# A change to a kernel

A Trainium2 kernel in raw Bass. Each change is traced through the code before it is run; then its result is given, and at the end why.

## The inputs

From the reference program:

~~~python
D_MODEL = 1024
BATCH = 1
SEQ = 512
DEPTH = 1
CHUNK = 64
QBLK = 128
ATT_HEADS = 16
ATT_HEAD_DIM = 64
ATT_WIDTH = ATT_HEADS * ATT_HEAD_DIM
POOL_WINDOWS = (2, 4, 8, 16)
POOL_GROUPS = len(POOL_WINDOWS)
POOL_WIDTH = D_MODEL
POOL_GROUP_DIM = POOL_WIDTH // POOL_GROUPS
SSM_EXPAND = 2
SSM_INNER = SSM_EXPAND * D_MODEL
SSM_HEAD_DIM = 64
SSM_HEADS = SSM_INNER // SSM_HEAD_DIM
SSM_GROUPS = 4
SSM_HEADS_PER_GROUP = SSM_HEADS // SSM_GROUPS
SSM_STATE = 128
SSM_CONV = 4
SSM_CONV_DIM = SSM_INNER + 2 * SSM_GROUPS * SSM_STATE
N_BRANCHES = 3
N_EXPERTS = 16
N_EXPERT_GROUPS = 4
EXPERTS_PER_GROUP = N_EXPERTS // N_EXPERT_GROUPS
TOP_K = 2
EXPERT_DFF = 512
MOE_BLOCK = 256
DEEPNORM_ALPHA = (2 * DEPTH) ** 0.25
DEEPNORM_BETA = (8 * DEPTH) ** -0.25
LN_EPS = 1e-5
RMS_EPS = 1e-6
IN_SPLITS = (ATT_WIDTH, ATT_WIDTH, ATT_WIDTH, ATT_HEADS, POOL_WIDTH,
             SSM_INNER, SSM_CONV_DIM, SSM_HEADS, N_BRANCHES * D_MODEL)
IN_WIDTH = sum(IN_SPLITS)
DEPTH_2 = 2
def setup_inputs(seed=0):
    out = dict(first_inputs(seed))
    for name, value in second_inputs(seed + 1).items():
        if name != "x":
            out[name + "_2"] = value
    return out
def setup_inputs(seed=0):
    import zlib
    import numpy as np
    out = dict(_drawn_inputs(seed))
    spreads = {}
    factors = {'b_forget': 44.68,
     'pool_scale': 3.384,
     'conv_b': 8.0,
     'd_skip': 6.687,
     'ssm_norm_w': 3.836,
     'b_ada': 2.943,
     'ln_ffn_b': 2.697,
     'mla_q_norm_2': 8.0,
     'mla_kv_norm_2': 8.0,
     'ssm_log_dt_2': 61.976,
     'ssm_a_re_2': 64.0,
     'ssm_a_im_2': 55.736,
     'ssm_b_re_2': 64.0,
     'ssm_b_im_2': 64.0,
     'ssm_c_re_2': 64.0,
     'ssm_c_im_2': 64.0,
     'ssm_b_glu_2': 64.0,
     'mlp_b1_2': 8.0,
     'mlp_b2_2': 6.092,
     'mod_mix_b_2': 8.0,
     'mod_ffn_b_2': 5.072,
     'ln_mix_b_2': 3.735,
     'ln_ffn_b_2': 3.889}
    for name, (base, spread) in spreads.items():
        noise = np.random.default_rng([zlib.crc32(name.encode()), seed]).standard_normal(out[name].shape)
        drawn = base * np.exp(spread * noise) if base else spread * noise
        out[name] = __import__('jax').numpy.asarray(drawn.astype(out[name].dtype))
    for name, factor in factors.items():
        out[name] = (out[name] * factor).astype(out[name].dtype)
    return out
~~~

## The kernel

This version passes the check below. Parts that the changes do not touch are left out, as marked.

~~~python
from contextlib import ExitStack, contextmanager
import math
import concourse.bass as bass
from concourse import mybir
F32 = mybir.dt.float32
I32 = mybir.dt.int32
F32R = mybir.dt.float32r
ALU = mybir.AluOpType
ACT = mybir.ActivationFunctionType
AX = mybir.AxisListType
P = 128
D = 1024
KD = D // P
T = 512
TB = T // P
STRIP = 512
FT = STRIP // P
HALF = STRIP // 2
# ... lines 19 to 22 left out
KG = SSM_INNER // G_SSM // P
# ... lines 24 to 38 left out
NE, EG, DFF = 16, 4, 512
# ... lines 40 to 79 left out
class Steps:
    def __init__(self, eng, sem, base=0):
        self.eng, self.sem, self.base, self.n = eng, sem, base, 0
    def __call__(self, ins):
        ins.then_inc(self.sem, 1)
        self.n += 1
        self.eng.wait_ge(self.sem, self.base + self.n)
# ... lines 87 to 90 left out
    def after(self, n):
        self.eng.wait_ge(self.sem, self.base + n)
class Kernel:
    def __init__(self, nc, stack, ins):
        self.nc, self.stack, self.ins = nc, stack, ins
        self.finished = []
        self.qkv_loaded = [stack.enter_context(nc.semaphore(f"qkv_loaded{slot}")) for slot in range(2)]
# ... lines 98 to 103 stand in the diff
        self.small_loaded = stack.enter_context(nc.semaphore("small_loaded"))
        self.ps = stack.enter_context(nc.psum_tensor("banks", [P, 8, 512], F32))
    def sb(self, name, shape, dt=F32, stack=None):
        row = 4 * math.prod(shape[1:])
        return (stack or self.stack).enter_context(self.nc.sbuf_tensor(name, shape, dt, align_bytes=ALIGN if row >= ALIGN else 32))
    @contextmanager
    def stage(self, name, *sems, primed=()):
        with ExitStack() as stack:
            s = {x: stack.enter_context(self.nc.semaphore(f"{name}_{x}")) for x in sems}
            self.primed = [(s[x], primed.count(x)) for x in dict.fromkeys(primed)]
            with self.nc.Block() as block:
                yield block, s, lambda n, shape, dt=F32: self.sb(f"{name}_{n}", shape, dt, stack)
            self.finished = list(s.values())
# ... lines 117 to 121 left out
def constant_tiles(k):
# ... lines 123 to 135 left out
    k.token_x = k.nc.dram_tensor("token_x", (P, TB * D), F32, kind="Internal").ap()
# ... lines 137 to 144 left out
def opening_stage(k, plain, xt, xn, qkv):
# ... lines 146 to 151 left out
    QK, QS = 2, 4
    with k.stage("opening", "rows_zeroed", "first_rows", "rows_loaded", *(f"x_loaded{b}" for b in range(TB)), "pool_step", "consts_ready",
                 "first_turned", "params_turned", "params_copied", "block_turned", "x_copied", "summed", "mean_ready", "squared", "log_done",
                 "root_done", "scaled", "n_turned", "n_copied", "exp_done", "silu_step", "silu_done", *(f"strip{n}" for n in range(2 * STRIPS)),
                 "vec_step", "acc_done", "whole_done", "cols_summed", "mod_step", "forget_loaded", "w_high", "w_low", "h_act", "h_dve",
# ... lines 157 to 160 left out
        sq, q = sb("sq", [P, D]), sb("q", [P, QS, T])
# ... lines 162 to 164 left out
        spare = plain.rearrange("p v k t -> p (v k t)")
# ... lines 166 to 172 left out
        def load_rows(eng, names, sem):
            for name in names:
# ... lines 175 to 183 left out
                eng.dma_start(dst, a).then_inc(sem, 16)
        later_rows = [name for name in places if name not in FIRST_ROWS]
        @block.sync
        def _(sp):
            k.clear(sp)
            for b in range(TB):
                sp.dma_start(xt[:, b, :], k.ins["x"][0, b * P:(b + 1) * P, :]).then_inc(s[f"x_loaded{b}"], 16)
# ... lines 191 to 217 left out
        def _(pe):
            def turn_block(b):
                pe.wait_ge(s[f"x_loaded{b}"], 16)
# ... lines 221 to 274 left out
        def _(act):
# ... lines 276 to 291 left out
            for b in range(TB):
                act.wait_ge(s["mean_ready"], b + 1)
                if b >= 1:
                    act.wait_ge(s["squared"], b)
                act.activation(sq[:], xt[:, b, :], ACT.Square, bias=mean[:, b:b + 1], accum_out=var[:, b:b + 1]).then_inc(s["squared"], 1)
            act.wait_ge(s["squared"], TB)
            act.activation(rstd[:], var[:], ACT.Ln, scale=1.0 / D, bias=k.eps_ln[:]).then_inc(s["log_done"], 1)
            act.wait_ge(s["log_done"], 1)
            act.activation(rstd[:], rstd[:], ACT.Exp, scale=-0.5).then_inc(s["root_done"], 1)
# ... lines 301 to 327 left out
        def _(dve):
            step = Steps(dve, s["vec_step"])
# ... lines 330 to 369 left out
            for b in range(TB):
                dve.wait_ge(s[f"x_loaded{b}"], 16)
                step(dve.tensor_reduce(total[:, b:b + 1], xt[:, b, :], AX.X, ALU.add))
                dve.tensor_scalar(mean[:, b:b + 1], total[:, b:b + 1], -1.0 / D, None, ALU.mult).then_inc(s["mean_ready"], 1)
            silu(0, "c")
            dve.wait_ge(s["mean_ready"], TB)
            dve.wait_ge(s["root_done"], 1)
            for b in range(TB):
                dve.wait_ge(s["block_turned"], b + 1)
                dve.tensor_scalar(xt[:, b, :], xt[:, b, :], mean[:, b:b + 1], rstd[:, b:b + 1], ALU.add, ALU.mult).then_inc(s["scaled"], 1)
# ... lines 380 to 403 left out
class Halves:
    def __init__(self, k, stack):
        self.k = k
        self.raw_loaded = [stack.enter_context(k.nc.semaphore(f"half_loaded{slot}")) for slot in range(4)]
        self.high_done, self.low_done, self.half_used = (stack.enter_context(k.nc.semaphore(f"half_{x}")) for x in ("high", "low", "used"))
        w_in, o = k.ins["w_in"][0], D // HALF
        gate = lambda branch: [columns(w_in, GATE0 + branch * D + n * HALF, HALF) for n in range(o)]
# ... lines 411 to 421 left out
        self.parts, plain = shared(self.k, name, [P, 2, 2, KD, HALF], stack)
# ... lines 423 to 464 left out
    def load(self, sp, n, src, base=0):
# ... lines 466 to 541 left out
def scan_softmax(k, s, units, scores, p_tiles, pt_tiles, values, nmax, rsum, rinv):
# ... lines 543 to 574 left out
    def vector(dve, i):
# ... lines 576 to 585 left out
        def normalise(n):
            b = units[n][1]
            dve.wait_ge(s["exp_done"], 1 + base + n + 1)
            step(dve.reciprocal(rinv[:, n:n + 1], rsum[:, n:n + 1]))
            row = p_tiles[:, n % 3, 0:(b + 1) * P]
            dve.tensor_scalar(row, row, rinv[:, n:n + 1], None, ALU.mult).then_inc(s["probs_done"], 1)
# ... lines 592 to 619 left out
def attention_stage(k, o, scratch, parts, halves):
# ... lines 621 to 624 left out
    MOD_STRIPS, MOD_KD = MOD_HALVES // 2, KD // 2
    MOD_TILES = MOD_STRIPS * FT
    GROUP = 32
    mod_matrices = (k.ins["mod_mix_w_2"], k.ins["mod_ffn_w_2"])
    with k.stage("attention", "bias_loaded", "forget_step", "forget_act", "w_high", "w_low", "proj_done", "proj_copied", "v_turned", "v_copied",
# ... lines 630 to 643 left out
        mod_rows = sb("mod_rows", [MOD_STRIPS * GROUP, 2, HALF])
# ... lines 645 to 688 left out
        def _(pe):
# ... lines 690 to 708 left out
            def scores(i, b):
                n = (b + 1) * P
                if b == 0:
                    pe.wait_ge(s["proj_copied"], 3 * i + 2)
                for hh in range(2):
                    unit, rows = UNITS * i + 2 * b + hh, slice(hh * HD, (hh + 1) * HD)
                    if unit >= 4:
                        pe.wait_ge(s["exp_done"], unit - 3)
                    pe.matmul(ps[:, unit % 4, 0:n], qt[rows, i % 2, b * P:n], kt[rows, i % 2, 0:n], start=True, stop=False)
                for hh in range(2):
                    unit = UNITS * i + 2 * b + hh
                    pe.matmul(ps[:, unit % 4, b * P:n], eye[:], mask[:], start=False, stop=True).then_inc(s["scores_done"], 1)
# ... lines 721 to 862 left out
        def _(dve):
# ... lines 864 to 876 left out
            def normalise(i, b):
                n = (b + 1) * P
                for hh in range(2):
                    unit = UNITS * i + 2 * b + hh
                    at = unit % UNITS
                    dve.wait_ge(s["exp_done"], unit + 1)
                    dve.reciprocal(rinv[:, at:at + 1], rsum[:, at:at + 1]).then_inc(s["inv_done"], 1)
                for hh in range(2):
                    unit = UNITS * i + 2 * b + hh
                    at = unit % UNITS
                    dve.wait_ge(s["inv_done"], unit + 1)
                    row = p_tiles[:, unit % 4, 0:n]
                    dve.tensor_scalar(row, row, rinv[:, at:at + 1], None, ALU.mult).then_inc(s["probs_done"], 1)
# ... lines 890 to 952 left out
        tiles += ahead[:4] + [("gate", i, f) for f in range(KG)] + ahead[4:]
# ... lines 954 to 968 left out
def ssm_stage(k, ys, halves, plain):
    ps = k.ps
    H, NH = R_SSM, G_SSM * R_SSM
# ... lines 972 to 976 left out
    gates = [t for t in range(TILES) if tiles[t][0] == "gate"]
# ... lines 978 to 985 left out
    with k.stage("ssm", "w_high", "w_low", "tile_done", "u_copied", "conv_step", "conv_done",
# ... lines 987 to 1007 left out
        sq = sb("sq", [P, 2, T])
# ... lines 1009 to 1029 left out
        def _(sp):
# ... lines 1031 to 1036 left out
            def load_rows(n):
                for head in (2 * n, 2 * n + 1):
                    sp.dma_start(row[head % DEEP], k.acs_store[head:head + 1, :].to_broadcast([P, T])).then_inc(s[f"row_loaded{head % DEEP}"], 16)
# ... lines 1040 to 1070 left out
        def _(pe):
# ... lines 1072 to 1112 left out
            def state(i, c):
# ... lines 1114 to 1116 left out
                elif c == 1:
                    pe.wait_ge(s["cb_ready"], i + 1)
# ... lines 1119 to 1147 left out
            def tile_at(i, n):
                if more(i, n) is not None:
                    tile(more(i, n))
# ... lines 1151 to 1187 left out
            for f in range(2):
                tile_at(i, 4 + f)
# ... lines 1190 to 1200 left out
        def _(act):
# ... lines 1202 to 1237 left out
            def tile_at(i, n):
                if more(i, n) is not None:
                    tile(more(i, n))
# ... lines 1241 to 1259 left out
            def square(i, f):
# ... lines 1261 to 1265 left out
                act.activation(sq[:, f % 2, :], ys[:, KG * i + f, :], ACT.Square).then_inc(s["sq_done"], 1)
# ... lines 1267 to 1275 left out
            for i in range(G_SSM):
# ... lines 1277 to 1280 left out
                tile_at(i, 0)
                follow(place["conv", i, NC - 1] + 1, last=True)
                if i == 0:
# ... lines 1284 to 1286 left out
                    turned = ps[:, 5, 0:2 * TB * NH].rearrange("p (j c h) -> p j c h", j=2, c=TB)
                    act.activation(small[0], turned[:, 0], ACT.Copy).then_inc(s["small_copied"], 1)
                    act.activation(small[1], turned[:, 1], ACT.Copy, scale=-1.0).then_inc(s["small_copied"], 1)
                copy_b(i)
                if i:
                    root(i - 1)
# ... lines 1293 to 1301 stand in the diff
                        follow(TILES)
                    if f + 1 < KG:
                        exponents(i, f + 1)
                    if i + 1 == G_SSM and f == 0:
                        act.wait_ge(s["conv_done"], NC * G_SSM)
                        act.wait_ge(s["xw_ready"], (TB - 1) * G_SSM)
                        act.wait_ge(s["cb_ready"], G_SSM)
# ... lines 1309 to 1314 left out
                tile_at(i, 8)
                square(i, KG - 1)
                tile_at(i, 9)
# ... lines 1318 to 1320 left out
        def _(dve):
# ... lines 1322 to 1366 left out
            def tile_at(i, n):
                if more(i, n) is not None:
                    tile(more(i, n))
# ... lines 1370 to 1378 left out
            def per_head(m, c, i):
                return m[:, c, H * i:H * (i + 1)].rearrange("p (h o) -> p h o", o=1).to_broadcast([P, H, P_SSM])
# ... lines 1381 to 1392 left out
            def mask_products(i):
                dve.wait_ge(s["cb_done"], i + 1)
                dve.tensor_tensor(cbm, ps[:, 3, :].rearrange("p (b n) -> p b n", b=TB),
                                  causal[:].rearrange("p (o n) -> p o n", o=1).to_broadcast([P, TB, P]), ALU.mult).then_inc(s["cb_ready"], 1)
# ... lines 1397 to 1408 left out
            def scores(i, f):
                for h in range(2 * f, 2 * f + 2):
                    head = H * i + h
                    dve.wait_ge(s["seg_exp"], head + 1)
                    out_step(dve.tensor_tensor(seg[:, h % DEEP, :], seg[:, h % DEEP, :], cbm.rearrange("p b n -> p (b n)"), ALU.mult))
                    dve.wait_ge(s["row_exp"], head + 1)
                    dve.tensor_tensor(rowx[:, h % DEEP, P:], rowx[:, h % DEEP, P:], xbc[i % 2][:, 1, P:], ALU.mult).then_inc(s["scores_ready"], 1)
# ... lines 1416 to 1421 left out
            def normalise(i, mine):
                dve.wait_ge(s["norm_step"], i + 1)
                for f in mine:
                    y = ys[:, KG * i + f, :]
                    dve.scalar_tensor_tensor(out=y, in0=y, scalar=k.col("ssm_norm_w", KG * i + f), in1=rstd, op0=ALU.mult,
                                             op1=ALU.mult).then_inc(s["group_done"], 1)
# ... lines 1428 to 1440 left out
            for i in range(G_SSM):
                if i == 0:
                    dve.wait_ge(k.x_stored, 16)
                tile_at(i, 0)
# ... lines 1445 to 1447 left out
                tile_at(i, 1)
                if i == 0:
                    dve.wait_ge(s["decay_done"], 3)
                for c in range(TB):
                    weigh(i, c)
                if more(i, 2) is not None:
# ... lines 1454 to 1466 stand in the diff
                        follow(TILES)
                    if f >= 1:
                        outputs(i, f - 1)
                    if f + 1 < KG:
                        scores(i, f + 1)
                    if i + 1 == G_SSM and f in (0, 3):
                        halves.low(dve, base + f // 3)
                tile_at(i, 8)
                outputs(i, KG - 1)
                tile_at(i, 9)
            normalise(G_SSM - 1, range(KG))
# ... lines 1478 to 1532 left out
def merge_stage(k, name, branch, halves, x, kt, merged):
# ... lines 1534 to 1541 left out
    with k.stage(name, "x_high", "x_low", "gate_ready", "vec_step", "x_back", "ada_loaded0", "ada_loaded1", "ada_step", "ada_used", "ada_summed",
                 "ada_copied", "mod_step", "dt_loaded", "dt_step", "dt_act", "dt_summed", "dt_out") as (block, s, sb):
        ada = LaterStrips(k, s, sb) if last else None
        if not last:
            NH = G_SSM * R_SSM
# ... lines 1547 to 1550 left out
        gate = k.w[:, 2, :].rearrange("p (c n) -> p c n", c=KD)
# ... lines 1552 to 1581 left out
        def _(pe):
# ... lines 1583 to 1593 left out
            if last:
                pe.wait_ge(s["vec_step"], 2 * HT)
                ada.sums(pe, 1)
        @block.scalar
        def _(act):
# ... lines 1599 to 1605 left out
            for n in range(N):
# ... lines 1607 to 1612 left out
                if n < PER:
                    act.wait_ge(halves.half_used, base + n + 1)
                    for c in tiles(n):
                        act.activation(gate[:, c, :], ps[:, c, :], ACT.Sigmoid).then_inc(s["gate_ready"], 1)
# ... lines 1617 to 1630 left out
            step = Steps(dve, s["vec_step"])
# ... lines 1632 to 1689 left out
def pool_stage(k, halves, pooled, merged):
# ... lines 1691 to 1695 left out
    with k.stage("pool", "zeroed", "zeros_ready", "counted", "copied", "vec_step", "windowed", "w_loaded", "gate_ready", "tile_done",
# ... lines 1697 to 1703 left out
        gate = k.w[:, 2, :].rearrange("p (c n) -> p c n", c=KD)
# ... lines 1705 to 1720 left out
        def _(pool):
# ... lines 1722 to 1731 left out
            pool.dma_start(k.rows.rearrange("(p n) d -> p n d", p=P), zeros[:].to_broadcast([P, NBLK, D])).then_inc(k.rows_zeroed, 16)
# ... lines 1733 to 1759 left out
        def _(act):
            halves.high(act, base + 1)
            for n in range(N):
# ... lines 1763 to 1765 left out
                for c in tiles(n):
                    if n < PER:
                        act.activation(u[:, c, PAD:], ps[:, c, :], ACT.Copy).then_inc(s["copied"], 1)
                    else:
                        act.activation(gate[:, c, :], ps[:, c % 4, :], ACT.Sigmoid).then_inc(s["gate_ready"], 1)
        @block.vector
        def _(dve):
            step = Steps(dve, s["vec_step"])
# ... lines 1774 to 1788 left out
            def combine(n):
                for c in tiles(n):
# ... lines 1791 to 1794 left out
                    dve.tensor_tensor(merged[:, c, :], merged[:, c, :], gate[:, c, :], ALU.add).then_inc(s["tile_free"], 1)
# ... lines 1796 to 1806 left out
def residual_stage(k, name, halves, x, x_parts, alpha, gate, mod_rows, first, router):
# ... lines 1808 to 1810 left out
    with k.stage(name, "x_high", "x_low", "x_scaled", "seventh_done", "evicted", "rows_stored", "router_loaded", "wide_ready", *norm_sems) as (block, s, sb):
        sq, sums = sb("sq", [P, 2, T]), sb("sums", [P, 2, T])
# ... lines 1813 to 1885 left out
NS = NE + 1
# ... lines 1887 to 1917 left out
class Experts:
# ... lines 1919 to 1925 left out
        self.parts, self.plain = shared(k, "expert_parts", [P, 2 * EH, KE * STRIP], stack)
        self.rows = k.rows.rearrange("(p n) d -> p n d", p=P)
        self.scattered, self.high_done, self.low_done, self.up_used, self.down_used = (
            sem(n) for n in ("rows_scattered", "expert_high", "expert_low", "expert_up_used", "expert_down_used"))
        self.x_loaded = [sem(f"expert_x_loaded{n}") for n in range(2)]
        self.raw_loaded = [sem(f"expert_loaded{h}") for h in range(EH)]
        self.y_gathered = [sem(f"y_gathered{b}") for b in range(TB)]
# ... lines 1933 to 1944 left out
    def load(self, sp, n, h, e=None):
# ... lines 1946 to 1954 left out
    def load_x(self, sp, n):
        sp.dma_start(self.xg[:, n % 2, :], self.rows[:, n, :]).then_inc(self.x_loaded[n % 2], 16)
    def high(self, act, n, h):
        act.wait_ge(self.raw_loaded[h], 16 * (n + 1))
        if n and h < 4:
            act.wait_ge(self.up_used, 4 * (n - 1) + h + 1)
# ... lines 1961 to 1966 left out
    def products(self, pe, n, h, out, x, first, start, stop):
# ... lines 1968 to 1972 left out
        mm.then_inc(self.up_used if h < 4 else self.down_used, 1)
def routing_stage(k, m, mod_rows, router):
# ... lines 1975 to 1979 left out
    with k.stage("routing", "consts_ready", "centred", "x_copied", "x_kept", "n_ready", "rows_ready", "rows_loaded", "wide_loaded", "scaled", "x_ready", "y_turned",
# ... lines 1981 to 1992 left out
        xt = m.plain[:, 4:6].rearrange("p h n -> p (h n)").rearrange("p (b d) -> p b d", b=TB)
# ... lines 1994 to 2010 left out
        def _(sp):
            k.clear(sp)
            for j in (1, 0):
                sp.dma_start(both_b[:, j, :], mod_rows[j:j + 1, :].to_broadcast([P, D])).then_inc(s["wide_loaded"], 16)
            sp.dma_start(row_pair[:], mod_rows[0:2, :]).then_inc(s["rows_loaded"], 16)
# ... lines 2016 to 2018 left out
            sp.dma_start(k.token_x, xt.rearrange("p b d -> p (b d)")).then_inc(s["x_kept"], 16)
# ... lines 2020 to 2093 left out
        def _(act):
            def squares(n):
                act.wait_ge(s["y_turned"], n + 1)
                if n >= 2:
                    act.wait_ge(s["squared"], n - 1)
                act.activation(junk[:, n % 2, :], ps[:, y_bank(n), :], ACT.Square, bias=neg_bias[:, 0:1],
                               accum_out=part[:, n:n + 1]).then_inc(s["squared"], 1)
# ... lines 2101 to 2106 left out
            def keep(n):
                h, b = n // TB, n % TB
                act.activation(xt[:, b, h * STRIP:(h + 1) * STRIP], ps[:, y_bank(n), :], ACT.Copy).then_inc(s["x_copied"], 1)
# ... lines 2110 to 2120 left out
            act.activation(var[:], var[:], ACT.Ln, bias=k.eps_ln[:]).then_inc(s["log_done"], 1)
            act.wait_ge(s["log_done"], 1)
            act.activation(root[:], var[:], ACT.Exp, scale=-0.5).then_inc(s["root_done"], 1)
            act.wait_ge(s["root_done"], 1)
# ... lines 2125 to 2134 left out
            for b in range(1, TB):
                act.activation(ys[:, b, :], xt[:, b, :], ACT.Identity, scale=root[:, b:b + 1], bias=pair[:, b, 1:2]).then_inc(s["n_ready"], 1)
# ... lines 2137 to 2146 left out
        def _(dve):
            step = Steps(dve, s["vec_step"])
            def over_all(t, n=NE):
                return t.rearrange("p (b o) -> p b o", o=1).to_broadcast([P, TB, n])
            def every(t):
                return t.rearrange("p (o n) -> p o n", o=1).to_broadcast([P, TB, NE])
# ... lines 2153 to 2155 left out
            def y_scaled(h):
                dve.wait_ge(s["wide_loaded"], 32)
                dve.wait_ge(s["x_copied"], TB * h + 1)
                dve.tensor_tensor(ys[:, 0, h * STRIP:(h + 1) * STRIP], xt[:, 0, h * STRIP:(h + 1) * STRIP], scale_b[:, h * STRIP:(h + 1) * STRIP],
# ... lines 2160 to 2183 left out
            dve.wait_ge(s["squared"], 2 * TB)
# ... lines 2185 to 2190 left out
            dve.wait_ge(s["root_done"], 1)
# ... lines 2192 to 2210 left out
            best = grank[:].rearrange("p b g -> p (b g)").rearrange("p (g o) -> p g o", o=1).to_broadcast([P, TB * GR, EG])
# ... lines 2212 to 2254 left out
            step(dve.tensor_tensor(passed[:], end[0:1, :].rearrange("p (o n) -> p o n", o=1).to_broadcast([1, SPILL, NE]),
                                   spill_no[:].rearrange("p (n o) -> p n o", o=1).to_broadcast([1, SPILL, NE]), ALU.is_le))
            step(dve.tensor_reduce(plan_f[:, 0:SPILL], passed[:], AX.X, ALU.add))
            step(dve.tensor_scalar(plan_f[:, 0:SPILL], plan_f[:, 0:SPILL], float(NE - 1), None, ALU.min))
            step(dve.tensor_scalar(plan_f[:, SPILL:], end[0:1, NE - 1:NE], -1.0, 0.0, ALU.add, ALU.max))
            step(dve.tensor_copy(m.plan[:], plan_f[:]))
# ... lines 2261 to 2267 stand in the diff
                 "y_copied", "y_stored0", "y_stored1", "spill_x_loaded", "spill_loaded0", "spill_loaded1", "spill_loaded2", "spill_x_turned",
                 "spill_x_copied", "gate_done", "up_done", "spill_sig", "spill_gated", "spill_hidden", "spill_turned", "spill_copied", "down_done",
                 "y_copied0", "y_copied1", "spill_stored", "block_done",
                 primed=("gate_done", "up_done", "down_done", "spill_x_turned", "spill_x_copied", "spill_turned", "y_copied0", "y_copied1",
                         "spill_stored", "spill_hidden")) as (block, s, sb):
        xt, xt_plain = shared(k, "expert_xt", [P, 2, KD, P], tiles)
# ... lines 2274 to 2277 left out
        def spilled(eng):
            return eng.value_load(m.plan[0:1, SPILL:SPILL + 1], min_val=0, max_val=SPILL - 1)
        @block.sync
        def _(sp):
# ... lines 2282 to 2285 left out
            for n in range(NS):
                if n + 2 < NS:
                    for h in range(4):
                        m.load(sp, n + 2, h, further if n + 2 == NE else None)
                    sp.wait_ge(s["x_turned"], n + 1)
                    m.load_x(sp, n + 2)
# ... lines 2292 to 2297 stand in the diff
            with sp.Fori(0, SPILL - 1) as n, sp.If(n < blocks):
                e = sp.value_load(m.plan[0:1, bass.ds(n + 1, 1)], min_val=0, max_val=NE - 1)
                sp.wait_ge(s["spill_x_turned"], 1 + n)
                sp.dma_start(xg[:, 0, :], m.rows[:, bass.ds(n + NS, 1), :].rearrange("p n d -> p (n d)")).then_inc(s["spill_x_loaded"], 16)
# ... lines 2302 to 2305 left out
                sp.wait_ge(m.low_done, EH * NS)
# ... lines 2307 to 2309 left out
        def _(pe):
            def turn(n):
                pe.wait_ge(m.x_loaded[n % 2], 16 * (n // 2 + 1))
# ... lines 2313 to 2322 left out
            for n in range(NS):
                pe.wait_ge(s["x_low"], n + 1)
                for slot in range(2):
                    for h in range(2):
                        m.products(pe, n, 2 * slot + h, ps[:, 2 + slot, :], xt, h * KE, h == 0, h == 1)
                if n + 1 < NS:
# ... lines 2329 to 2335 left out
            down(NS - 1)
            pe.wait_ge(s["y_copied"], 2 * NS)
# ... lines 2338 to 2367 left out
        def _(act):
            wide = ps[:, 0:2, :].rearrange("p b n -> p (b n)")
            def high_x(n):
                act.wait_ge(s["x_turned"], n + 1)
                act.activation(xt[:, 0].rearrange("p k n -> p (k n)"), wide, ACT.Copy).then_inc(s["x_high"], 1)
            def high_hidden(n):
                act.wait_ge(s["hidden_turned"], n + 1)
                act.activation(ht[:, 0].rearrange("p k n -> p (k n)"), ps[:, 4, :], ACT.Copy).then_inc(s["hidden_high"], 1)
            def copy_y(n, half):
                if half == 0 and n >= 2:
                    act.wait_ge(s[f"y_stored{n % 2}"], 16 * (n // 2))
                act.wait_ge(m.down_used, 2 * n + half + 1)
                act.activation(y[:, n % 2, half * STRIP:(half + 1) * STRIP], ps[:, 5 + half, :], ACT.Copy).then_inc(s["y_copied"], 1)
            def store_y(n):
                act.wait_ge(s["y_copied"], 2 * n + 2)
                act.dma_start(m.rows[:, n, :], y[:, n % 2, :]).then_inc(s[f"y_stored{n % 2}"], 16)
            high_x(0)
            for n in range(NS):
                if n:
                    high_hidden(n - 1)
                if n + 1 < NS:
                    m.high(act, n + 1, 0)
                    m.high(act, n + 1, 1)
                act.wait_ge(m.up_used, 4 * n + 2)
                act.activation(sig[:], ps[:, 2, :], ACT.Sigmoid).then_inc(s["sig_done"], 1)
                if n + 1 < NS:
                    m.high(act, n + 1, 2)
                    m.high(act, n + 1, 3)
                    high_x(n + 1)
                for half in range(2):
# ... lines 2398 to 2411 stand in the diff
                act.activation(xt_plain[:, 0, 0:4, :], ps[:, 0, :].rearrange("p (c n) -> p c n", c=4), ACT.Copy).then_inc(s["spill_x_copied"], 1)
            blocks = spilled(act)
            with act.Fori(0, SPILL - 1) as n, act.If(n < blocks):
                copy_rows(n)
                act.wait_ge(s["gate_done"], 1 + n + 1)
                act.wait_ge(s["spill_hidden"], 1 + n)
                act.activation(sig[:], ps[:, 2, :], ACT.Sigmoid).then_inc(s["spill_sig"], 1)
                act.wait_ge(s["spill_turned"], 1 + n + 1)
# ... lines 2420 to 2431 stand in the diff
            def low_x(n):
                dve.wait_ge(s["x_high"], n + 1)
                dve.tensor_tensor(xt[:, 1].rearrange("p k n -> p (k n)"), wide, xt[:, 0].rearrange("p k n -> p (k n)").bitcast(F32),
                                  ALU.subtract).then_inc(s["x_low"], 1)
            def low_hidden(n):
                dve.wait_ge(s["hidden_high"], n + 1)
                dve.tensor_tensor(ht[:, 1].rearrange("p k n -> p (k n)"), ps[:, 4, :], ht[:, 0].rearrange("p k n -> p (k n)").bitcast(F32),
                                  ALU.subtract).then_inc(s["hidden_low"], 1)
# ... lines 2440 to 2442 left out
            for n in range(NS):
                if n:
                    low_hidden(n - 1)
                if n + 1 < NS:
# ... lines 2447 to 2450 left out
                if n + 1 < NS:
                    m.low(dve, n + 1, 2)
                dve.wait_ge(s["gated"], n + 1)
                dve.wait_ge(m.up_used, 4 * n + 4)
                dve.tensor_tensor(hidden[:], t[:], ps[:, 3, :], ALU.mult).then_inc(s["hidden_done"], 1)
                if n + 1 < NS:
                    m.low(dve, n + 1, 3)
# ... lines 2458 to 2471 stand in the diff
                dve.tensor_tensor(t[:], ps[:, 2, :], sig[:], ALU.mult).then_inc(s["spill_gated"], 1)
                dve.wait_ge(s["spill_gated"], n + 1)
                dve.wait_ge(s["up_done"], 1 + n + 1)
                dve.wait_ge(s["spill_turned"], 1 + n)
# ... lines 2476 to 2496 stand in the diff
            for b in range(TB):
                for j in range(2):
                    pool.indirect_dma_start(rows[j][:, b, :], None, k.rows,
                                            bass.IndirectOffsetOnAxis(ap=m.slots[j][:, b:b + 1], axis=0)).then_inc(m.y_gathered[b], 16)
        @block.vector
        def _(dve):
            step = Steps(dve, s["vec_step"])
            def normed(b):
                dve.wait_ge(s["root_done"], b + 1)
                dve.tensor_scalar(rows[0][:, b, :], rows[0][:, b, :], mean[:, b:b + 1], root[:, b:b + 1], ALU.add, ALU.mult).then_inc(s["normed"], 1)
            for b in range(TB):
# ... lines 2508 to 2516 stand in the diff
            normed(TB - 1)
            for c in range(1, KD, 2):
                dve.wait_ge(s["turned"], c + 1)
                dve.tensor_scalar(k.x[:, c, :], ps[:, c, :], k.col("ln_ffn_g", c), k.col("ln_ffn_b", c), ALU.mult, ALU.add).then_inc(s["x_ready"], 1)
        @block.tensor
        def _(pe):
            for b in range(TB):
                pe.wait_ge(s["normed"], b + 1)
                for c in range(KD):
                    mm = pe.transpose(ps[:, c, b * P:(b + 1) * P], rows[0][:, b, c * P:(c + 1) * P], k.ident[:])
                    if b == TB - 1:
                        mm.then_inc(s["turned"], 1)
        @block.scalar
        def _(act):
            act.preload_act_table_set("natural_log_exp_and_others")
            def first_scaled(b):
                act.wait_ge(m.y_gathered[b], 32)
                x = rows[0][:, b, :]
                act.activation(x, x, ACT.Copy, scale=m.weights[0][:, b:b + 1]).then_inc(s["first_scaled"], 1)
            first_scaled(0)
            first_scaled(1)
            for b in range(TB):
                act.wait_ge(s["added"], b + 1)
                if b >= 1:
                    act.wait_ge(s["squared"], b)
                act.activation(sq, rows[0][:, b, :], ACT.Copy, scale=-1.0 / D, accum_out=mean[:, b:b + 1]).then_inc(s["mean_ready"], 1)
                act.wait_ge(s["mean_ready"], b + 1)
                act.activation(sq, rows[0][:, b, :], ACT.Square, bias=mean[:, b:b + 1], accum_out=var[:, b:b + 1]).then_inc(s["squared"], 1)
                act.wait_ge(s["squared"], b + 1)
                act.activation(root[:, b:b + 1], var[:, b:b + 1], ACT.Ln, scale=1.0 / D, bias=k.eps_ln[:]).then_inc(s["log_done"], 1)
                act.wait_ge(s["log_done"], b + 1)
                act.activation(root[:, b:b + 1], root[:, b:b + 1], ACT.Exp, scale=-0.5).then_inc(s["root_done"], 1)
                if b + 2 < TB:
                    first_scaled(b + 2)
            for c in range(0, KD, 2):
                act.wait_ge(s["turned"], c + 1)
# ... lines 2553 to 2561 left out
class LatentLoads:
    WIDTH = QL + KVL + ROPE
    def __init__(self, k):
        self.k = k
        self.done = k.stack.enter_context(k.nc.semaphore("latent_loaded"))
# ... lines 2567 to 2569 left out
def latent_stage(k, loads, cq, ckv, k_pe, cos, sin):
    ps = k.ps
    half = ROPE // 2
    with k.stage("latent", "freq_ready", "pos_loaded", "h_ready", "pos_ready", "angle_done", "vec_step", "sin_done", "proj_done", "sq_done", "ms_done", "log_done",
                 "root_done") as (block, s, sb):
# ... lines 2575 to 2578 left out
        sq = sb("sq", [P, 3, T])
# ... lines 2580 to 2591 left out
        def _(pe):
# ... lines 2593 to 2599 left out
            def mean_square(j):
                _, first, n, _ = NORMS[j]
                pe.wait_ge(s["sq_done"], first + n)
                for c in range(n):
                    mm = pe.matmul(ps[:, 5 + j, :], k.ones[:], sq[:, first + c, :], start=(c == 0), stop=(c == n - 1))
# ... lines 2605 to 2616 left out
        def _(act):
            act.wait_ge(s["proj_done"], 1)
            act.activation(sq[:, 0, :], ps[:, 1, :], ACT.Square).then_inc(s["sq_done"], 1)
            act.wait_ge(s["vec_step"], 15)
# ... lines 2621 to 2624 left out
            act.activation(sq[:, 1, :], ps[:, 2, :], ACT.Square).then_inc(s["sq_done"], 1)
            def invert(j):
                act.wait_ge(s["ms_done"], j + 1)
                act.activation(root[:, j, :], ps[:, 5 + j, :], ACT.Ln, scale=1.0 / NORMS[j][0], bias=k.eps_rms[:]).then_inc(s["log_done"], 1)
                act.wait_ge(s["log_done"], j + 1)
                act.activation(root[:, j, :], root[:, j, :], ACT.Exp, scale=-0.5).then_inc(s["root_done"], 1)
            invert(0)
            act.wait_ge(s["proj_done"], 4)
            act.activation(sq[:, 2, :], ps[:, 3, :], ACT.Square).then_inc(s["sq_done"], 1)
            invert(1)
        @block.vector
        def _(dve):
            step = Steps(dve, s["vec_step"])
# ... lines 2638 to 2650 left out
            for j, (_, first, n, norm) in enumerate(NORMS):
                dve.wait_ge(s["root_done"], j + 1)
# ... lines 2653 to 2658 left out
    half = ROPE // 2
# ... lines 2660 to 2682 left out
def latent_attention_stage(k, cq, ckv, k_pe, cos, sin, o_parts, ahead):
# ... lines 2684 to 2686 left out
    with k.stage("latent_attention", "w_loaded0", "w_loaded1", "qp_done", "qn_done", "kn_done", "v_done", "qn_copied", "kn_copied", "v_copied", "rope_step",
# ... lines 2688 to 2702 left out
        def _(pe):
# ... lines 2704 to 2733 left out
            def turn(g):
# ... lines 2735 to 2739 left out
                mm.then_inc(s["turned"], 1)
# ... lines 2741 to 2775 left out
        def _(act):
# ... lines 2777 to 2791 left out
            def exponent(g):
                n = u.width(g)
                act.wait_ge(s["max_done"], g + 1)
                if g >= 3:
                    act.wait_ge(s["turned"], g - 2)
                act.activation(u.p[:, g % 3, 0:n], ps[:, g % 3, 0:n], ACT.Exp, bias=u.nmax[:, g:g + 1], accum_out=u.rsum[:, g:g + 1]).then_inc(s["exp_done"], 1)
            def copy_turned(g):
                n = u.width(g)
                act.wait_ge(s["turned"], g + 1)
# ... lines 2801 to 2821 left out
        def _(dve):
# ... lines 2823 to 2836 left out
            def normalise(g):
                dve.wait_ge(s["exp_done"], g + 1)
                dve.reciprocal(u.rinv[:, g:g + 1], u.rsum[:, g:g + 1]).then_inc(s["inverted"], 1)
                dve.wait_ge(s["inverted"], g + 1)
                row = u.p[:, g % 3, 0:u.width(g)]
                dve.tensor_scalar(row, row, u.rinv[:, g:g + 1], None, ALU.mult).then_inc(s["probs_done"], 1)
# ... lines 2843 to 2874 left out
        self.k, self.x, self.sq, self.d_sum, self.q_sum = k, k.x, sq, d_sum, q_sum
# ... lines 2876 to 2924 left out
        before = self.x[:, 0, :] if c == 1 else self.d_sum
# ... lines 2926 to 2931 left out
        before = self.sq[:, 0, :] if c == 1 else self.q_sum
# ... lines 2933 to 2961 left out
        dve.tensor_tensor(x, x, self.rstd, ALU.mult).then_inc(s["normed"], 1)
def tail_stage(k, layer, w_mix, x_parts, big, divided, out=None, ahead=None, beside=None):
# ... lines 2964 to 2974 left out
    with k.stage(name, "high_done", "low_done", "tile_done", "cols_step", "x_scaled", "evicted", "h_done", "x_high", "x_low", "x_ready",
# ... lines 2976 to 3039 left out
        def _(pool):
# ... lines 3041 to 3044 left out
            scale, shift, gate = (k.mod[:, ffn + j * KD:ffn + (j + 1) * KD] for j in (1, 0, 2))
# ... lines 3046 to 3216 left out
        def _(dve):
# ... lines 3218 to 3251 left out
                    dve.tensor_tensor(q[:, c % 2, :], r[:, c % 2, :], r[:, c % 2, :], ALU.mult).then_inc(s["squared"], 1)
# ... lines 3253 to 3257 left out
            def normalise(norm, parts_before, split):
                norm.dve_centre(dve, 0)
                norm.dve_centre(dve, 1)
                norm.dve_var(dve)
                norm.dve_centre(dve, 2)
                norm.dve_centre(dve, 3)
                for c in range(KD):
                    norm.dve_scale(dve, c)
                    if c + 4 < KD:
                        norm.dve_centre(dve, c + 4)
                    if split and c >= 1:
                        x_low(c - 1, parts_before)
                if split:
                    x_low(KD - 1, parts_before)
# ... lines 3272 to 3345 left out
        self.s, self.dve, self.step = s, dve, Steps(dve, s["vec_step"])
# ... lines 3347 to 3528 left out
        step = Steps(dve, s["vec_step"])
# ... lines 3530 to 3775 left out
            step = Steps(dve, s["vec_step"])
# ... lines 3777 to 3991 left out
def shared(k, name, shape, stack=None):
    at = -(-k.nc.sbuf_base // ALIGN) * ALIGN
    parts = k.sb(name, shape, F32R, stack)
    plain = k.nc.alloc_sbuf_tensor_at(name + "_plain", shape, F32, offset=at)
    return parts[:], plain[:]
def second_block(k, out, loads):
    big, k.big_plain = shared(k, "big", [P, 2, K2 // 2, T])
    k.hp2, plain = shared(k, "h_parts_second", [P, 2, KD, T])
    k.h, g = plain[:, 0], plain[:, 1]
# ... lines 4001 to 4008 left out
    parts, plain = shared(k, "late_parts", [P, 2, 2, KD, HALF])
    late = [plain[:, n].rearrange("p v k n -> p (v k n)") for n in range(2)]
# ... lines 4011 to 4023 left out
def build(nc, ins, out):
    with ExitStack() as stack:
# ... lines 4026 to 4029 left out
        with ExitStack() as strips:
# ... lines 4031 to 4038 left out
            mod_rows = nc.dram_tensor("mod_rows", (3, D), F32, kind="Internal").ap()
            with ExitStack() as mix:
                k.hp, plain = shared(k, "h_parts", [P, 2, KD, T], mix)
# ... lines 4042 to 4044 left out
                with ExitStack() as branch:
                    o = k.sb("attended", [P, KD, T], stack=branch)
                    with ExitStack() as front:
                        qkv = k.sb("qkv_parts", [P, 3, 2, KD, P], F32R, stack=front)
                        xt = merged[:].rearrange("p k t -> p (k t)").rearrange("p (b d) -> p b d", b=TB)
                        opening_stage(k, plain, xt, o, qkv)
# ... lines 4051 to 4054 left out
                with ExitStack() as branch:
# ... lines 4056 to 4058 left out
                    ssm_stage(k, ys, halves, halves_plain)
                    merge_stage(k, "merge_ssm", 2, halves, ys, KI, merged)
                    residual_stage(k, "mix_out", halves, merged, ys_parts, ALPHA_1, 16, mod_rows, 24, router)
# ... lines 4062 to 4068 stand in the diff
        second_block(k, out, latent)
_INS = ["x", "c", "w_in", "b_forget", "w_attn_o", "w_pool", "pool_scale", "conv_w", "conv_b", "dt_bias", "a_log", "d_skip",
        "ssm_norm_w", "w_ssm_o", "w_out", "w_ada", "b_ada", "ln_mix_g", "ln_mix_b", "ln_ffn_g", "ln_ffn_b", "w_router",
# ... lines 4072 to 4091 left out
~~~

## The check

Each version is built for the chip and then run in the instruction-level simulator with its race detector on. The run must end, and the outputs must be finite and agree with the reference within bounds. A version can fail by a data race, a semaphore race, a deadlock, NaN or inf, wrong values, a read of memory that it has not written, or a refusal by the build. The simulator fills memory that was never written with NaN and refuses most reads of bytes that still belong to an earlier tile.

## Change 1, to the kernel above

~~~diff
--- before.py
+++ after.py
@@ -98,6 +98,7 @@
         self.raw_loaded = [stack.enter_context(nc.semaphore(f"raw_loaded{slot}")) for slot in range(4)]
         self.raw_base = [0] * 4
         self.ssm_loaded = [stack.enter_context(nc.semaphore(f"ssm_loaded{slot}")) for slot in range(4)]
+        self.x_kept_loaded = stack.enter_context(nc.semaphore("x_kept_loaded"))
         self.rows_zeroed = stack.enter_context(nc.semaphore("rows_zeroed"))
         self.x_stored = stack.enter_context(nc.semaphore("x_stored"))
         self.x_back = stack.enter_context(nc.semaphore("x_back"))
@@ -1293,9 +1294,10 @@
                 if i == 0:
                     act.wait_ge(s["decay_done"], 2)
                     act.activation(wend[:], wend[:], ACT.Exp).then_inc(s["decay_done"], 1)
-                for n in range(1, 4):
+                for n in range(1, 3):
                     tile_at(i, n)
                 exponents(i, 0)
+                tile_at(i, 3)
                 for f in range(KG):
                     tile_at(i, 4 + f)
                     if i + 1 == G_SSM and f == 2:
@@ -1454,13 +1456,12 @@
                     form(more(i, 2))
                 tile_at(i, 2)
                 mask_products(i)
-                if i:
-                    normalise(i - 1, range(0, 2))
+                dve.wait_ge(s["cb_ready"], i + 1)
+                scores(i, 0)
                 tile_at(i, 3)
                 states(i)
-                scores(i, 0)
                 if i:
-                    normalise(i - 1, range(2, KG))
+                    normalise(i - 1, range(KG))
                 for f in range(KG):
                     tile_at(i, 4 + f)
                     if i + 1 == G_SSM and f == 2:
@@ -2261,7 +2262,10 @@
             dve.wait_ge(s["all_issued"], 1)
             for h in range(2):
                 m.low(dve, 0, h)
-def experts_stage(k, m):
+def combine_room(m):
+    xt = m.plain[:, 4:6].rearrange("p h n -> p (h n)").rearrange("p (b d) -> p b d", b=TB)
+    return xt, m.plain[:, 6, 0:D]
+def experts_stage(k, m, mod_rows):
     ps = k.ps
     w1, w3, w2 = k.ins["w_exp_gate"][0], k.ins["w_exp_up"][0], k.ins["w_exp_down"][0]
     with ExitStack() as tiles, k.stage("experts", "x_turned", "x_high", "x_low", "sig_done", "gated", "hidden_done", "hidden_turned", "hidden_high", "hidden_low",
@@ -2292,6 +2296,10 @@
                 if n + 1 < NS:
                     for h in (4, 5):
                         m.load(sp, n + 1, h, further if n + 1 == NE else None)
+            xt_kept, gate = combine_room(m)
+            sp.wait_ge(m.up_used, 4 * NS)
+            sp.dma_start(gate, mod_rows[2:3, :].to_broadcast([P, D])).then_inc(k.x_kept_loaded, 16)
+            sp.dma_start(xt_kept.rearrange("p b d -> p (b d)"), k.token_x).then_inc(k.x_kept_loaded, 16)
             blocks = spilled(sp)
             sp.wait_ge(m.low_done, m.done[NS - 1, 3])
             sp.wait_ge(s["x_turned"], NS)
@@ -2398,14 +2406,16 @@
                     m.high(act, n, 4 + half)
                     if n:
                         copy_y(n - 1, half)
+                    if n + 1 == NS and half == 0:
+                        high_hidden(n)
                 if n:
                     store_y(n - 1)
-            high_hidden(NS - 1)
             copy_y(NS - 1, 0)
             copy_y(NS - 1, 1)
             store_y(NS - 1)
-            for j in range(2):
-                act.wait_ge(s[f"y_stored{j}"], 16 * ((NS + 1 - j) // 2))
+            def rows_stored(eng):
+                for j in range(2):
+                    eng.wait_ge(s[f"y_stored{j}"], 16 * ((NS + 1 - j) // 2))
             def copy_rows(n):
                 act.wait_ge(s["spill_x_turned"], 1 + n + 1)
                 act.wait_ge(s["up_done"], 1 + n)
@@ -2420,12 +2430,14 @@
                 act.wait_ge(s["down_done"], 1 + 2 * n)
                 act.activation(ht_plain[:, 0], ps[:, 4, :].rearrange("p (c n) -> p c n", c=KE), ACT.Copy).then_inc(s["spill_copied"], 1)
                 act.wait_ge(s["down_done"], 1 + 2 * n + 1)
+                rows_stored(act)
                 act.activation(y[:, 0, 0:STRIP], ps[:, 5, :], ACT.Copy).then_inc(s["y_copied0"], 1)
                 act.wait_ge(s["y_copied0"], 1 + n + 1)
                 act.wait_ge(s["y_copied1"], 1 + n + 1)
                 act.dma_start(m.rows[:, bass.ds(n + NS, 1), :].rearrange("p n d -> p (n d)"), y[:, 0, :]).then_inc(s["spill_stored"], 16)
                 act.wait_ge(s["spill_stored"], 1 + 16 * (n + 1))
                 act.sem_inc(s["block_done"], 1)
+            rows_stored(act)
         @block.vector
         def _(dve):
             wide = ps[:, 0:2, :].rearrange("p b n -> p (b n)")
@@ -2458,14 +2470,13 @@
                     low_x(n + 1)
                 for half in range(2):
                     m.low(dve, n, 4 + half)
-            low_hidden(NS - 1)
+                    if n + 1 == NS and half == 0:
+                        low_hidden(n)
             def copy_rows(n):
                 dve.wait_ge(s["spill_x_turned"], 1 + n + 1)
                 dve.wait_ge(s["up_done"], 1 + n)
                 dve.tensor_copy(xt_plain[:, 0, 4:8, :], ps[:, 1, :].rearrange("p (c n) -> p c n", c=4)).then_inc(s["spill_x_copied"], 1)
             blocks = spilled(dve)
-            for j in range(2):
-                dve.wait_ge(s[f"y_stored{j}"], 16 * ((NS + 1 - j) // 2))
             with dve.Fori(0, SPILL - 1) as n, dve.If(n < blocks):
                 copy_rows(n)
                 dve.wait_ge(s["spill_sig"], n + 1)
@@ -2476,21 +2487,21 @@
                 dve.tensor_tensor(hidden[:], t[:], ps[:, 3, :], ALU.mult).then_inc(s["spill_hidden"], 1)
                 dve.wait_ge(s["down_done"], 1 + 2 * n + 2)
                 dve.wait_ge(s["spill_stored"], 1 + 16 * n)
+                for j in range(2):
+                    dve.wait_ge(s[f"y_stored{j}"], 16 * ((NS + 1 - j) // 2))
                 dve.tensor_copy(y[:, 0, STRIP:], ps[:, 6, :]).then_inc(s["y_copied1"], 1)
 def combine_stage(k, m, mod_rows, latent):
     ps = k.ps
-    with k.stage("combine", "gate_loaded", "x_loaded", "first_scaled", "added", "vec_step", "mean_ready", "squared", "log_done", "root_done", "normed", "turned",
+    with k.stage("combine", "first_scaled", "added", "vec_step", "mean_ready", "squared", "log_done", "root_done", "normed", "turned",
                  "x_ready") as (block, s, sb):
         rows = [m.plain[:, 2 * j:2 * j + 2].rearrange("p h n -> p (h n)").rearrange("p (b d) -> p b d", b=TB) for j in range(2)]
-        xt = m.plain[:, 4:6].rearrange("p h n -> p (h n)").rearrange("p (b d) -> p b d", b=TB)
-        gate, sq = m.plain[:, 6, 0:D], m.plain[:, 7, 0:D]
+        xt, gate = combine_room(m)
+        sq = m.plain[:, 7, 0:D]
         mean, var, root = (sb(n, [P, TB]) for n in ("mean", "var", "root"))
         @block.sync
         def _(sp):
             k.clear(sp)
-            sp.dma_start(gate, mod_rows[2:3, :].to_broadcast([P, D])).then_inc(s["gate_loaded"], 16)
-            sp.dma_start(xt.rearrange("p b d -> p (b d)"), k.token_x).then_inc(s["x_loaded"], 16)
-            sp.wait_ge(s["x_loaded"], 16)
+            sp.wait_ge(m.y_gathered[TB - 1], 32)
             latent(sp)
         @block.gpsimd
         def _(pool):
@@ -2508,9 +2519,8 @@
                 x = rows[0][:, b, :]
                 dve.wait_ge(s["first_scaled"], b + 1)
                 step(dve.scalar_tensor_tensor(out=x, in0=rows[1][:, b, :], scalar=m.weights[1][:, b:b + 1], in1=x, op0=ALU.mult, op1=ALU.add))
-                dve.wait_ge(s["gate_loaded"], 16)
+                dve.wait_ge(k.x_kept_loaded, 32)
                 step(dve.tensor_tensor(x, x, gate, ALU.mult))
-                dve.wait_ge(s["x_loaded"], 16)
                 dve.scalar_tensor_tensor(out=x, in0=xt[:, b, :], scalar=ALPHA_1, in1=x, op0=ALU.mult, op1=ALU.add).then_inc(s["added"], 1)
                 if b >= 1:
                     normed(b - 1)
@@ -4062,7 +4072,7 @@
             with ExitStack() as ffn:
                 experts = Experts(k, ffn)
                 routing_stage(k, experts, mod_rows, router)
-                experts_stage(k, experts)
+                experts_stage(k, experts, mod_rows)
                 latent = LatentLoads(k)
                 combine_stage(k, experts, mod_rows, latent)
         k.w = k.w_second
~~~

### Trace

1. The diff, hunk by hunk.
 - A kernel-long semaphore `x_kept_loaded` is added.
 - ssm scalar: `exponents(i, 0)` moves ahead of `tile_at(i, 3)`.
 - ssm vector: a wait on `cb_ready` is added, `scores(i, 0)` moves ahead of `tile_at(i, 3)` and `states(i)`, and both halves of `normalise(i - 1)` are joined after `states(i)`.
 - `combine_room` names `m.plain` slots 4:6 and 6. `experts_stage` receives `mod_rows`.
 - experts sync: a wait for `up_used >= 4 * NS`, then two DMAs into those slots.
 - experts scalar and vector: `high_hidden(16)` and `low_hidden(16)` move between halves 0 and 1 of the last trip. The `y_stored` waits move next to the writes of `y[:, 0]`, and the scalar engine repeats them at the end.
 - combine: the two loads and their semaphores go. Sync waits for `y_gathered[TB - 1]`, vector for `x_kept_loaded` at 32.
 - `build` passes `mod_rows`.

2. ssm vector, first trip i=0. `mask_products(0)` waits `cb_done >= 1`, writes `cbm` and increments `cb_ready` to 1. `scores(0, 0)` now follows at once and reads `cbm` on the same engine. The DRAIN does not make a same-engine read-after-write safe, according to the Trainium skill on VectorE. The new line `dve.wait_ge(s["cb_ready"], i + 1)` provides the order. For i=3 it waits for 4, the fourth increment.

3. Can scores deadlock? It waits `seg_exp >= 8i+1`, then `row_exp >= 8i+1`, and so on for two heads. The scalar engine issues `exponents(i, 0)` after tiles 1 and 2, and vector has passed tile 2 as well. Had the scalar engine kept tile 3 first, it might have waited on vector's tile 3; both engines move together, so neither needs the other's tile 3 first. The previous group's last products are complete, since `outputs(i - 1, KG - 1)` ran on vector in trip i-1. The seg and rowx slots of heads 8i, 8i+1 can therefore be freed. The position of `load_rows` in the sync stream and the body of `exponents` are left out. `row` slots are reused at distance `DEEP`, so loads ahead of use are possible, yet this cannot be confirmed.

4. Other operands of scores: `xbc[i % 2][:, 1, P:]` is convolved data. `cb_done` follows the tensor products for the same group; the operands of those products are left out. `rowx` is guarded by `row_exp`. In the printed lines of this stage, bank 3 is read only by `mask_products`. Whether `states` uses `out_step` is left out; `Steps` waits on its own count, so its own use survives a reorder.

5. `normalise(i - 1, range(KG))` waits `norm_step >= i` and reads `rstd`. The next `root` is called in trip i+1, after squares whose `ys` tiles come from `outputs(i, ...)`, later on vector. `ys` tiles of group i-1 are distinct from group i's. `group_done` gets the same four increments per group. Nothing printed between the old and the new place waits for it.

6. Prefetch, sync queue. Each n makes four `products` calls with h<4, each adding 1 to `up_used`, so n=16 ends at 68 = 4*17. All weight loads of the loop over n precede the wait: n+2 reaches 16 at n=14, and h 4,5 of n=16 are issued at n=15. No cycle arises from sync stopping there.

7. Are slots 4, 5 and 6 really released by `up_used`? `parts` has 2*EH slots. If half h takes slots 2h and 2h+1, slots 4..6 are h=2 and h=3 high, all up weights, and the wait at 68 covers their last readers. If the layout were high at h and low at EH+h, slots 4,5 would be down weights, and the DMA would race with `m.high(act, 16, 4)`. The indexing lines (2098-style bodies of `high`, `low`, `products`) are left out. In the printed lines the routing stage forms low parts for h=0,1 only (`m.low(dve, 0, h)`), which with `xt` in 4:6 fits either layout. The printed lines show no fault, but this stays the largest open point.

8. Could spill blocks overwrite the prefetched data? Spill sync waits are `low_done >= m.done[NS-1, 3]`, then `low_done >= EH * NS`. Those are waits for staging buffers consumed by `low`, not for parts read by the tensor engine. Loading spill weights into parts would have needed `up_used`/`down_used` waits. The addresses are left out, but the waits point to staging. `xt_plain` and `ht_plain` are other tiles.

9. The DRAM sources. `token_x` is stored in routing with `x_kept`. Slots 4:6 are rewritten by expert weights during the experts stage, and that semaphore belongs to routing, so the store must have completed there; the wait itself is left out. `mod_rows[2:3]` likely predates this stage, since rows 0:2 of the same tensor are read in routing.

10. Two DMAs share `x_kept_loaded`. An intermediate value would be ambiguous, but vector waits for 32, the full sum, before reading gate or xt. The semaphore is not in a stage's list, so `k.clear` leaves it alone, and it is used once. Flight across the stage boundary is harmless: combine writes slots 0..3 by gather and slot 7 as `sq`; slots 4..6 are only read.

11. `high_hidden(16)`: does it overwrite `ht[:, 0]` while `down(15)` reads it? Before, `copy_y(15, 1)` stood ahead with `down_used >= 32`. Now only `copy_y(15, 0)` precedes, at 31, so the second product of `down(15)` may be open by that wait alone. The other guard is `hidden_turned >= 17`. Matmuls complete in program order, so if the transpose of hidden 16 is issued after `down(15)`, the guard covers it. That order is in left-out lines 2329 to 2335. `down(15)` fills the time in which `hidden` 16 is gated, and `down(NS - 1)` alone stands after the loop, so that order is the natural one. No printed line contradicts it.

12. Is there a cycle at n=16? Vector does `low(16, 4)`, then waits `hidden_high >= 17`. Scalar waits for the transpose, which needs `hidden_done` 17, issued by vector before the half loop. `down(15)` needs `low(15, 5)`, `hidden_low` 16 and the copies of y 14, all finished in trip 15 or at the head of 16. Then both engines reach half 1. `ht[:, 1]` follows `hidden_high`, thus the same guard.

13. `y` in the spill loop: `y_stored0` reaches 16*9=144 (n=0,2..16), `y_stored1` 16*8=128; the formula gives (18)//2=9 and (17)//2=8. Both engines wait before writing `y[:, 0]`. With zero blocks, the final `rows_stored(act)` still completes all stores before the stage ends and its semaphores are cleared.

14. Combine: gathers come from gpsimd and do not depend on sync, so sync's wait for 32 on `y_gathered[3]` ends (two gathers of 16). `latent(sp)` only starts at another time. Removed waits `gate_loaded` and `x_loaded` are replaced by the 32. The semaphore total rises by one for long-lived ones; it cannot be formed from the printed lines.

15. Weighing: no printed line gives a fault. The riskiest new access is the prefetch into slots 4..6, closed by `sp.wait_ge(m.up_used, 4 * NS)` under the 2h layout; next is the early `high_hidden(16)`, closed by `hidden_turned`. If one of these fails, a data race would be met. A pass is the forecast.

Verdict before the run: it passes the check (chance of passing: 75 in 100).

### Result

The version passed the check. It also gave the right result on a Trainium2 chip.

## Why change 1 passed

A near version failed with a data race:

~~~text
RaceCondition: Single-core race (core 0)
READ(w_49) without proper synchronization with prior op WRITE(w_49) which is DVE instruction #720, but this READ is only synchronized with DVE instructions through #716.
Prior Instruction I-7630 : DVE TensorTensor wait:S[ssm_cb_done]>=1 out=[dt.float32@w_49_set+9216:[[12288, 128], [1, 512]]] in=[dt.float32@banks_set+1536:[[4096, 128], [1, 512]], dt.float32@ssm_parts_plain_5033_set+3708:[[8192, 128], [0, 4], [1, 128]]] op=AluOpType.mult  update:S[ssm_cb_ready]++1
[cut]
~~~

From that version to this one:

~~~diff
--- before.py
+++ after.py
@@ -1457,4 +1457,5 @@
                 tile_at(i, 2)
                 mask_products(i)
+                dve.wait_ge(s["cb_ready"], i + 1)
                 scores(i, 0)
                 tile_at(i, 3)
~~~

The change issues `scores(i, 0)` directly after `mask_products(i)`. The first writes `cbm` and the second reads it, both on the Vector engine. In the kernel before the change, `tile_at(i, 3)` and `states(i)` stood between them, and from the second trip on also `normalise(i - 1, range(0, 2))`. Which wait in their left-out bodies ordered the pair there is not printed.

The line that keeps the new order right is `dve.wait_ge(s["cb_ready"], i + 1)`. `mask_products` attaches its increment of `cb_ready` to the `tensor_tensor` that writes `cbm`, once per group, so trip i waits for exactly that write.

The near version differs by this line alone. Its message names the prior write as DVE #720, a TensorTensor that waits on `ssm_cb_done`, reads `banks_set+1536` (bank 3 of 512 columns), writes [128, 512] and increments `ssm_cb_ready`. That is the `cbm` product of trip 0. The read is ordered only through #716. The reader is cut from the message; it is likely the first `seg` multiply of `scores(0, 0)`.

The deciding rule comes from the message and from the Trainium skill on VectorE: same-engine issue order and the DRAIN do not make a read after a write safe, while a semaphore wait does.

The trace in hindsight. The forecast was right. Step 2 decided it: it paired the `cbm` write with the early read and closed the pair with the `cb_ready` wait, the very line whose absence fails the near version. No conclusion of a step is found false. Step 7 gives a wrong line number: the left-out parts of `high`, `low` and `products` are lines 1961 to 1966 and 1968 to 1972, while line 2098 belongs to the routing stage.

Several closings rested on left-out lines: the `row` loads in step 3, the other users of bank 3 in step 4, the slot layout in step 7, the wait on `x_kept` in step 9 and the transpose order in step 11. The checked run reported no race or deadlock there, which settles those doubts for the simulator. The chip run shows a right result but does not prove each order.

To carry over. When a reorder puts a Vector instruction right behind the Vector instruction that writes its operand, check for a wait on that writer's own increment, because instructions moved from between them may have carried the only wait.
